# Start-up load order with PE warm-up matmuls, one shared PSUM pool, and a rewritten final layer norm in a two-layer hybrid trunk

A Trainium2 kernel in Tile, reviewed for correctness before it was run.

## The reference

~~~python
import math
import jax
import jax.numpy as jnp
from jax import lax
import numpy as np
D_MODEL = 1024
BATCH = 1
SEQ = 256
DEPTH = 2
DEC_BATCH = 1
DEC_SEQ = 32
PAST_LEN = 512
CHUNK = 64
N_META = 16
H_RET = 4
DK_RET = D_MODEL // 8
DV_RET = 2 * DK_RET
H_SB = 8
D_SB = D_MODEL // 8
Q_BLOCK = 128
POOL_WINDOWS = (2, 4, 8, 16)
N_POOL_GROUPS = 4
D_POOL = D_MODEL
DG_POOL = D_POOL // N_POOL_GROUPS
POOL_BUF = max(POOL_WINDOWS) - 1
N_BRANCH = 3
D_BRANCH = D_MODEL
D_FF = ((8 * D_MODEL // 3 + 127) // 128) * 128
ROPE_BASE = 10000.0
LN_EPS = 1e-5
ALPHA = (2 * DEPTH) ** 0.25
BETA = (8 * DEPTH) ** -0.25
IN_SPLITS = (H_RET * DK_RET, H_RET * DK_RET, H_RET * DV_RET, H_RET * DV_RET,
             H_SB * D_SB, H_SB * D_SB, H_SB * D_SB, D_POOL, N_BRANCH * D_MODEL)
D_IN = sum(IN_SPLITS)
kernel_name = 'hybrid_retention_stickbreak_pool_stream'
def layer_norm(x, g, b):
    xf = x.astype(jnp.float32)
    mu = xf.mean(-1, keepdims=True)
    var = jnp.square(xf - mu).mean(-1, keepdims=True)
    return ((xf - mu) * lax.rsqrt(var + LN_EPS) * g + b).astype(x.dtype)
def head_norm(x, g):
    xf = x.astype(jnp.float32)
    mu = xf.mean(-1, keepdims=True)
    var = jnp.square(xf - mu).mean(-1, keepdims=True)
    return ((xf - mu) * lax.rsqrt(var + LN_EPS) * g).astype(x.dtype)
def swiglu(x, w_up, w_down):
    gate, up = jnp.split(x @ w_up, 2, axis=-1)
    return (jax.nn.silu(gate) * up) @ w_down
def rotary(x, pos0):
    T = x.shape[1]
    half = x.shape[-1] // 2
    inv_freq = ROPE_BASE ** (-jnp.arange(half, dtype=jnp.float32) / half)
    ang = (pos0 + jnp.arange(T, dtype=jnp.float32))[:, None] * inv_freq[None, :]
    cos = jnp.cos(ang)[None, :, None, :]
    sin = jnp.sin(ang)[None, :, None, :]
    xf = x.astype(jnp.float32)
    x1, x2 = xf[..., :half], xf[..., half:]
    return jnp.concatenate([x1 * cos - x2 * sin, x2 * cos + x1 * sin], axis=-1)
def retention_log_decay():
    return jnp.log1p(-jnp.exp(jnp.linspace(math.log(1.0 / 32), math.log(1.0 / 512), H_RET,
                                           dtype=jnp.float32)))
def retention(q, k, v, s0):
    B, T, H, _ = q.shape
    L = min(CHUNK, T)
    n = T // L
    lg = retention_log_decay()
    i = jnp.arange(L, dtype=jnp.float32)
    diff = i[:, None] - i[None, :]
    d_intra = jnp.where(diff >= 0, jnp.exp(lg[:, None, None] * jnp.maximum(diff, 0.0)), 0.0)
    d_q = jnp.exp(lg[None, :] * (i[:, None] + 1.0))
    d_k = jnp.exp(lg[None, :] * (L - 1.0 - i[:, None]))
    d_c = jnp.exp(lg * L)
    def chunks(a):
        return a.astype(jnp.float32).reshape(B, n, L, H, a.shape[-1]).transpose(1, 0, 2, 3, 4)
    def step(s, xs):
        qc, kc, vc = xs
        att = jnp.einsum('blhk,bmhk->bhlm', qc, kc) * d_intra[None]
        o = (jnp.einsum('bhlm,bmhv->blhv', att, vc)
             + jnp.einsum('blhk,bhkv->blhv', qc, s) * d_q[None, :, :, None])
        s = s * d_c[None, :, None, None] + jnp.einsum('bmhk,bmhv->bhkv', kc * d_k[None, :, :, None], vc)
        return s, o
    s, o = lax.scan(step, s0.astype(jnp.float32), (chunks(q), chunks(k), chunks(v)))
    o = o.transpose(1, 0, 2, 3, 4).reshape(B, T, H, v.shape[-1])
    return o.astype(v.dtype), s.astype(s0.dtype)
def stick_breaking(q, k_all, v_all, q_start):
    B, T, H, D = q.shape
    S = k_all.shape[1]
    qb = min(Q_BLOCK, T)
    nb = T // qb
    scale = D ** -0.5
    key_idx = jnp.arange(S)
    q_blocks = q.reshape(B, nb, qb, H, D).transpose(1, 0, 2, 3, 4)
    def block(args):
        qblk, b = args
        z = jnp.einsum('bqhd,bshd->bhqs', qblk, k_all, preferred_element_type=jnp.float32) * scale
        q_idx = q_start + b * qb + jnp.arange(qb)
        visible = (key_idx[None, :] < q_idx[:, None])[None, None]
        log_stay = jnp.where(visible, jax.nn.log_sigmoid(-z), 0.0)
        later = lax.cumsum(log_stay, axis=3, reverse=True) - log_stay
        w = jnp.where(visible, jnp.exp(jax.nn.log_sigmoid(z) + later), 0.0)
        return jnp.einsum('bhqs,bshd->bqhd', w.astype(v_all.dtype), v_all,
                          preferred_element_type=jnp.float32).astype(v_all.dtype)
    out = lax.map(block, (q_blocks, jnp.arange(nb)))
    return out.transpose(1, 0, 2, 3, 4).reshape(B, T, H, D)
def pool_mixer(u, buf, mix_w, scale):
    B, T, C = u.shape
    Lb = buf.shape[1]
    z = jnp.concatenate([buf, u], axis=1)
    csum = jnp.concatenate([jnp.zeros((B, 1, C), jnp.float32),
                            jnp.cumsum(z.astype(jnp.float32), axis=1)], axis=1)
    idx = Lb + jnp.arange(T)
    hi = csum[:, Lb + 1:]
    uf = u.astype(jnp.float32)
    parts = []
    for g, w in enumerate(POOL_WINDOWS):
        sl = slice(g * DG_POOL, (g + 1) * DG_POOL)
        lo = jnp.maximum(idx + 1 - w, 0)
        cnt = jnp.minimum(idx + 1, w).astype(jnp.float32)
        parts.append((hi[..., sl] - csum[:, lo, sl]) / cnt[None, :, None] - uf[..., sl])
    pooled = jnp.stack(parts, axis=2).astype(u.dtype)
    mixed = jnp.einsum('btgc,gcd->btgd', pooled, mix_w).reshape(B, T, C) * scale
    return mixed, z[:, -POOL_BUF:]
def trunk_layer(h, past_k, past_v, s0, pool_buf, pos0, lp):
    (w_in, ret_g, pool_w, pool_scale, w_branch, w_out,
     up1, down1, up2, down2, ln_g, ln_b) = lp
    B, T, _ = h.shape
    h = layer_norm(ALPHA * h + 0.5 * swiglu(h, up1, down1), ln_g[0], ln_b[0])
    points = np.cumsum(IN_SPLITS)[:-1].tolist()
    q_r, k_r, v_r, g_r, q_s, k_s, v_s, u, gates = jnp.split(h @ w_in, points, axis=-1)
    q_r = rotary(q_r.reshape(B, T, H_RET, DK_RET), pos0)
    k_r = rotary(k_r.reshape(B, T, H_RET, DK_RET), pos0) * (DK_RET ** -0.5)
    o_r, s_new = retention(q_r, k_r, v_r.reshape(B, T, H_RET, DV_RET), s0)
    o_r = head_norm(o_r, ret_g).reshape(B, T, H_RET * DV_RET) * jax.nn.silu(g_r)
    k_s = k_s.reshape(B, T, H_SB, D_SB)
    v_s = v_s.reshape(B, T, H_SB, D_SB)
    k_all = jnp.concatenate([past_k, k_s], axis=1)
    v_all = jnp.concatenate([past_v, v_s], axis=1)
    o_s = stick_breaking(q_s.reshape(B, T, H_SB, D_SB), k_all, v_all, past_k.shape[1])
    o_s = o_s.reshape(B, T, H_SB * D_SB)
    o_p, buf_new = pool_mixer(u, pool_buf, pool_w, pool_scale)
    branch = jnp.stack([o_r, o_s, o_p], axis=2)
    proj_b = jnp.einsum('btnc,ncd->btnd', branch, w_branch)
    gate = jax.nn.sigmoid(gates.reshape(B, T, N_BRANCH, D_MODEL))
    mix = (gate * proj_b).sum(axis=2) @ w_out
    h = layer_norm(ALPHA * h + mix, ln_g[1], ln_b[1])
    h = layer_norm(ALPHA * h + 0.5 * swiglu(h, up2, down2), ln_g[2], ln_b[2])
    return h, (k_s, v_s, s_new, buf_new)
def setup_inputs(seed: int = 0) -> dict:
    key = jax.random.key(seed)
    ks = jax.random.split(key, 20)
    f32 = jnp.float32
    nrm = lambda k, shape: jax.random.normal(k, shape, f32)
    return {
        'x_prompt': nrm(ks[0], (BATCH, SEQ, D_MODEL)),
        'x_sample': nrm(ks[1], (DEC_BATCH, DEC_SEQ, D_MODEL)),
        'cache_sb_k': nrm(ks[2], (DEPTH, DEC_BATCH, PAST_LEN, H_SB, D_SB)),
        'cache_sb_v': nrm(ks[3], (DEPTH, DEC_BATCH, PAST_LEN, H_SB, D_SB)),
        'state_ret': 0.5 * nrm(ks[4], (DEPTH, DEC_BATCH, H_RET, DK_RET, DV_RET)),
        'state_pool': nrm(ks[5], (DEPTH, DEC_BATCH, POOL_BUF, D_POOL)),
        'meta_tokens': nrm(ks[6], (N_META, D_MODEL)),
        'w_in': nrm(ks[7], (DEPTH, D_MODEL, D_IN)) * D_MODEL ** -0.5,
        'ret_norm_g': 1.0 + 0.1 * nrm(ks[8], (DEPTH, H_RET, DV_RET)),
        'pool_mix_w': nrm(ks[9], (DEPTH, N_POOL_GROUPS, DG_POOL, DG_POOL)) * DG_POOL ** -0.5,
        'pool_scale': 1.0 + 0.1 * nrm(ks[10], (DEPTH, D_POOL)),
        'w_branch': nrm(ks[11], (DEPTH, N_BRANCH, D_BRANCH, D_MODEL)) * (D_BRANCH ** -0.5 * BETA),
        'w_out': nrm(ks[12], (DEPTH, D_MODEL, D_MODEL)) * (D_MODEL ** -0.5 * BETA),
        'ffn1_up': nrm(ks[13], (DEPTH, D_MODEL, 2 * D_FF)) * D_MODEL ** -0.5,
        'ffn1_down': nrm(ks[14], (DEPTH, D_FF, D_MODEL)) * (D_FF ** -0.5 * BETA),
        'ffn2_up': nrm(ks[15], (DEPTH, D_MODEL, 2 * D_FF)) * D_MODEL ** -0.5,
        'ffn2_down': nrm(ks[16], (DEPTH, D_FF, D_MODEL)) * (D_FF ** -0.5 * BETA),
        'ln_g': 1.0 + 0.1 * nrm(ks[17], (DEPTH, 3, D_MODEL)),
        'ln_b': 0.02 * nrm(ks[18], (DEPTH, 3, D_MODEL)),
    }
def reference(x_prompt, x_sample, cache_sb_k, cache_sb_v, state_ret, state_pool, meta_tokens,
              w_in, ret_norm_g, pool_mix_w, pool_scale, w_branch, w_out,
              ffn1_up, ffn1_down, ffn2_up, ffn2_down, ln_g, ln_b):
    dt = meta_tokens.dtype
    B = x_prompt.shape[0]
    bc = lambda a: jnp.broadcast_to(a, (B,) + a.shape[1:])
    h_meta = meta_tokens[None]
    h_p = x_prompt
    h_s = x_sample
    pk_l, pv_l, ps_l, pb_l = [], [], [], []
    sk_l, sv_l, ss_l, sb_l = [], [], [], []
    for l in range(DEPTH):
        lp = (w_in[l], ret_norm_g[l], pool_mix_w[l], pool_scale[l], w_branch[l], w_out[l],
              ffn1_up[l], ffn1_down[l], ffn2_up[l], ffn2_down[l], ln_g[l], ln_b[l])
        empty_kv = jnp.zeros((1, 0, H_SB, D_SB), dt)
        h_meta, (mk, mv, ms, mbuf) = trunk_layer(
            h_meta, empty_kv, empty_kv, jnp.zeros((1, H_RET, DK_RET, DV_RET), dt),
            jnp.zeros((1, 0, D_POOL), dt), 0, lp)
        h_p, (pk, pv, ps, pbuf) = trunk_layer(
            h_p, bc(mk), bc(mv), bc(ms), bc(mbuf), N_META, lp)
        h_s, (sk, sv, ss, sbuf) = trunk_layer(
            h_s, cache_sb_k[l], cache_sb_v[l], state_ret[l], state_pool[l], N_META + PAST_LEN, lp)
        pk_l.append(jnp.concatenate([bc(mk), pk], axis=1))
        pv_l.append(jnp.concatenate([bc(mv), pv], axis=1))
        ps_l.append(ps)
        pb_l.append(pbuf)
        sk_l.append(sk)
        sv_l.append(sv)
        ss_l.append(ss)
        sb_l.append(sbuf)
    new_sb_k_prompt = jnp.stack(pk_l)
    new_sb_v_prompt = jnp.stack(pv_l)
    new_ret_prompt = jnp.stack(ps_l)
    new_pool_prompt = jnp.stack(pb_l)
    new_sb_k_sample = jnp.stack(sk_l)
    new_sb_v_sample = jnp.stack(sv_l)
    new_ret_sample = jnp.stack(ss_l)
    new_pool_sample = jnp.stack(sb_l)
    return (h_p, h_s, new_sb_k_prompt, new_sb_v_prompt, new_ret_prompt, new_pool_prompt,
            new_sb_k_sample, new_sb_v_sample, new_ret_sample, new_pool_sample)
_drawn_inputs = setup_inputs
def setup_inputs(seed=0):
    import zlib
    import numpy as np
    out = dict(_drawn_inputs(seed))
    spreads = {}
    factors = {'cache_sb_k': 7.931,
     'cache_sb_v': 3.026,
     'state_pool': 3.698,
     'ret_norm_g': 6.93,
     'pool_scale': 4.793}
    for name, (base, spread) in spreads.items():
        noise = np.random.default_rng([zlib.crc32(name.encode()), seed]).standard_normal(out[name].shape)
        drawn = base * np.exp(spread * noise) if base else spread * noise
        out[name] = jnp.asarray(drawn.astype(out[name].dtype))
    for name, factor in factors.items():
        out[name] = (out[name] * factor).astype(out[name].dtype)
    return out
~~~

## The kernel before

This version passed the check below.

Parts that the change does not touch are left out, as marked.

~~~python
import math
from contextlib import ExitStack
import numpy as np
import concourse.bass as bass
import concourse.tile as tile
from concourse import mybir
from concourse._compat import with_exitstack
F32 = mybir.dt.float32
F32R = mybir.dt.float32r
AF = mybir.ActivationFunctionType
ALU = mybir.AluOpType
D = 1024
KD = 8
SEQ = 256
DEPTH = 2
SMP = 32
PAST = 512
META = 16
MP = META + SEQ
T = MP + SMP
HR = 4
DV = 256
HS = 8
POOLB = 15
DFF = 2816
KF = DFF // 128
EPS = 1e-5
ALPHA = (2 * DEPTH) ** 0.25
EPS_S = EPS / (ALPHA * ALPHA)
SCALE = 128.0 ** -0.5
TW = T + 2
UCHUNKS = 16
TPD = 8
NRAW = 5
AHEAD = 3
TPB = 8
NT_T = 16
LN_SET, SIG_SET, SILU_SET = "natural_log_exp_and_others", "sigmoid_and_others", "silu_and_others"
NT_W = 7
LEAD, LEAD_K = 3, (range(0, 6), range(6, KD))
FIRST, FIRST_K = 2, (range(0, 2), range(2, 4), range(4, KD))
def weight_tiles(l):
    out = []
    def chunk(name, pre, ks, n):
        for k in ks:
            out.append((name, pre, k, n))
    def product(name, ns, first=False):
        n, parts = (FIRST, FIRST_K) if first else (LEAD, LEAD_K)
        for ks in parts:
            for i in ns[:n]:
                chunk(name, (l,), ks, i)
        for i in ns[n:]:
            chunk(name, (l,), range(KD), i)
    ups = [i for j in range(KF) for i in (j, KF + j)]
    product("ffn1_up", ups, l == 0)
    for n in range(KD):
        chunk("ffn1_down", (l,), range(KF), n)
    product("w_in", [base + 4 * g + i for g in range(2) for base in (32, 40, 24) for i in range(4)])
    for n in range(24):
# ... lines 60 to 80 left out
POOL_GROUPS = (3, 2, 1, 0)
POOL_ORDER = tuple(2 * g + i for g in POOL_GROUPS for i in range(2))
def tables():
    t = {}
    t["ident"] = np.eye(128, dtype=np.float32)
    t["ones"] = np.full((128, 128), 1.0 / 1024, np.float32)
    i = np.arange(128)
# ... lines 88 to 137 left out
TABLES, GAMMA32 = tables()
TAB_OFF = {}
_o = 0
for _k, _v in TABLES.items():
    TAB_OFF[_k] = (_o, _v.shape[1:])
    _o += int(np.prod(_v.shape[1:]))
TAB_W = _o
VEC_RG, VEC_PS = 96, 112
VEC_W = 128
@with_exitstack
def trunk(ctx, tc, xT, wts, kc_d, vc_d, s0_d, sp_d, vec_d, tab_d, y_d, kv_d, ret_d, pool_d):
    nc = tc.nc
    PSUM = bass.MemoryType.PSUM
    const = ctx.enter_context(tc.tile_pool(name="const", bufs=1))
    quad = ctx.enter_context(tc.tile_pool(name="quad", bufs=20))
    wraw = ctx.enter_context(tc.tile_pool(name="wraw", bufs=NRAW))
    whl = ctx.enter_context(tc.tile_pool(name="whl", bufs=4))
    tmp = ctx.enter_context(tc.tile_pool(name="tmp", bufs=2))
    psd = ctx.enter_context(tc.tile_pool(name="psd", bufs=3, space=PSUM))
    psa = ctx.enter_context(tc.tile_pool(name="psa", bufs=5, space=PSUM))
    V, A, G, PE, SP = nc.vector, nc.scalar, nc.gpsimd, nc.tensor, nc.sync
    def newquad(name, dt=F32):
        return quad.tile([128, 4, TW], dt, tag="q", name=name)
    def pair(name):
        return [newquad(f"{name}{i}") for i in range(2)]
    def pair_r(name):
        return ([newquad(f"{name}h{i}", F32R) for i in range(2)],
                [newquad(f"{name}l{i}", F32R) for i in range(2)])
    def t304(name, dt=F32):
        return tmp.tile([128, T], dt, tag="t", name=name, bufs=NT_T)
    def t560(name, dt=F32):
        return tmp.tile([128, 576], dt, tag="w", name=name, bufs=NT_W)
    def pa():
        return psa.tile([128, 512], F32, tag="a", name="pa")
    def tt(e, out, a, b, op):
        e.tensor_tensor(out=out, in0=a, in1=b, op=op)
    def stt(e, out, a, s, b, op0, op1):
        e.scalar_tensor_tensor(out=out, in0=a, scalar=s, in1=b, op0=op0, op1=op1)
    def act(out, in_, f=AF.Copy, **kw):
        A.activation(out, in_, f, **kw)
    tab = const.tile([128, TAB_W], F32, name="tab")
    vec = const.tile([128, VEC_W], F32, name="vec")
    onesr = const.tile([128, 2, 128], F32R, name="onesr")
    ym = [const.tile([128, 2, 4, 32], F32, name=f"ym{i}") for i in range(2)]
    def TB(k):
        o, s = TAB_OFF[k]
        ap = tab[:, o:o + int(np.prod(s))]
        if len(s) == 2:
            ap = ap.rearrange("p (a b) -> p a b", a=s[0])
        return ap
    ident = TB("ident")
    ntiles = wts.shape[0] * TPD
    raws, his, los = {}, {}, {}
    state = {"raw": 0, "blk": 0, "pos": 0}
    def fetch(i):
        if i < wts.shape[0]:
            raws[i] = wraw.tile([128, TPD * 128], F32, tag="raw", name="raw")
            SP.dma_start(out=raws[i], in_=wts[i])
    def prep_hi(b):
        if b * TPB < ntiles:
            hi = whl.tile([128, TPB * 128], F32R, tag="hi", name="whi", bufs=AHEAD + 2)
            act(hi, raws[b])
            his[b] = hi
    def prep_lo(b):
        if b * TPB < ntiles:
            lo = whl.tile([128, TPB * 128], F32R, tag="lo", name="wlo", bufs=AHEAD + 1)
            tt(V, lo, raws[b], his[b].bitcast(F32), ALU.subtract)
            los[b] = lo
            raws.pop(b)
            fetch(b + NRAW)
    def begin(h, hl):
        A.preload_act_table_set(SILU_SET)
        for i in range(2):
            raws[i] = wraw.tile([128, TPD * 128], F32, tag="raw", name="raw")
        parts = ((0, 0, 2, (0, 2)), (0, 2, 4, None), (0, 4, 8, (2, 4)), (1, 0, 4, (4, 6)), (1, 4, 8, (6, 8)))
        for i, a, b, x in parts:
            SP.dma_start(out=raws[i][:, a * 128:b * 128], in_=wts[i, :, a * 128:b * 128])
            if x:
                q = slice(x[0] % 4, x[0] % 4 + 2)
                SP.dma_start(out=h[x[0] // 4][:, q, 0:T], in_=xT[x[0] // 4, :, q])
        for i in range(2, NRAW):
            fetch(i)
        for i in range(2):
            his[i] = whl.tile([128, TPB * 128], F32R, tag="hi", name="whi", bufs=AHEAD + 2)
            los[i] = whl.tile([128, TPB * 128], F32R, tag="lo", name="wlo", bufs=AHEAD + 1)
        for i, a, b, x in parts:
            p = slice(a * 128, b * 128)
            act(his[i][:, p], raws[i][:, p])
            tt(V, los[i][:, p], raws[i][:, p], his[i][:, p].bitcast(F32), ALU.subtract)
            for n in range(*(x or (0, 0))):
                split(hl[0][n // 4][:, n % 4, 0:T], hl[1][n // 4][:, n % 4, 0:T], h[n // 4][:, n % 4, 0:T])
        for i in range(2):
            raws.pop(i)
            fetch(NRAW + i)
        prep_hi(2)
        state["blk"] = 2
    def wtile():
        p = state["pos"]
        state["pos"] += 1
        b = p // TPB
        while state["blk"] <= b + AHEAD:
            prep_hi(state["blk"] + 1)
            prep_lo(state["blk"])
            state["blk"] += 1
        his.pop(b - 1, None)
        los.pop(b - 1, None)
        hi, lo = his[b], los[b]
        o = (p % TPB) * 128
        return hi[:, o:o + 128], lo[:, o:o + 128]
    side = []
# ... lines 248 to 257 left out
    def defer(n, fn):
        later.append([n, fn])
    def flush_later():
        for e in list(later):
# ... lines 262 to 267 left out
                later.remove(e)
                e[1]()
    stages = []
    def start(gen):
        try:
            next(gen)
            stages.append(gen)
        except StopIteration:
            pass
    def advance():
        for g in list(stages):
            try:
                next(g)
            except StopIteration:
                stages.remove(g)
    def settle():
        while stages:
            advance()
    def dense(xs, c0, c1=T, pool=None, nside=2):
        pump(nside)
        tick()
        ps = pa() if pool == "a" else psd.tile([128, 512], F32, tag="d", name="pd")
        n = len(xs)
        o = ps[:, c0:c1]
        for k, (xh, xl) in enumerate(xs):
            wh, wl = wtile()
            PE.matmul(o, wh, xh[:, c0:c1], start=(k == 0), stop=False)
            PE.matmul(o, wh, xl[:, c0:c1], start=False, stop=False)
            PE.matmul(o, wl, xh[:, c0:c1], start=False, stop=(k == n - 1))
        advance()
        return ps
    def dense_lead(specs, parts, between=None):
        out = []
        for p, ks in enumerate(parts):
            for i, (xs, c0, c1, pool) in enumerate(specs):
                if p == 0:
                    pump(2)
                    tick()
                    out.append(pa() if pool == "a" else psd.tile([128, 512], F32, tag="d", name="pd"))
                o = out[i][:, c0:c1]
                for k in ks:
                    (xh, xl), (wh, wl) = xs[k], wtile()
                    PE.matmul(o, wh, xh[:, c0:c1], start=(k == 0), stop=False)
                    PE.matmul(o, wh, xl[:, c0:c1], start=False, stop=False)
                    PE.matmul(o, wl, xh[:, c0:c1], start=False, stop=(k == len(xs) - 1))
                if p == len(parts) - 1:
                    advance()
            if p == 0 and between:
                between()
        return out
    def hl_list(hl, n):
        return [(hl[0][k // 4][:, k % 4], hl[1][k // 4][:, k % 4]) for k in range(n)]
    def split(hi, lo, src, e=None):
        act(hi, src)
        tt(e or V, lo, src, hi.bitcast(F32), ALU.subtract)
    def rstd0(y, var, eps_i):
        act(y, var, AF.Ln, bias=TB("eps")[:, eps_i:eps_i + 1])
        act(y, y, AF.Exp, scale=-0.5)
    def rstd1(y, t, var, eps_i):
        tt(V, t, y, y, ALU.mult)
        stt(V, t, var, (EPS_S, EPS)[eps_i], t, ALU.add, ALU.mult)
        V.tensor_scalar(out=t, in0=t, scalar1=-0.5, scalar2=1.5, op0=ALU.mult, op1=ALU.add)
        tt(V, y, y, t, ALU.mult)
    def copy_to(dst, x, b):
        if b is None:
            act(dst, x)
        else:
            act(dst, x, AF.Identity, bias=b)
    def silu_to(dst, x, b):
        if b is None:
            act(dst, x, AF.Silu)
        else:
            act(dst, x, AF.Silu, bias=b)
    def mul_to(dst, x, b, y):
        if b is None:
            tt(V, dst, y, x, ALU.mult)
        else:
            stt(V, dst, x, b, y, ALU.add, ALU.mult)
    def split_t(x):
        n = x.shape[-1]
        hi, lo = t304("st_hi", F32R)[:, 0:n], t304("st_lo", F32R)[:, 0:n]
        split(hi, lo, x)
        return hi, lo
    def mean(i, parts, c):
        p = pa()
        PE.matmul(p[:, c], onesr[:, i], parts[0], start=True, stop=False)
        PE.matmul(p[:, c], onesr[:, i], parts[1], start=False, stop=True)
        return p
    class Norm:
        def __init__(self, h, c0, gi, final=False, acts=None):
            self.h, self.c0, self.gi, self.final, self.acts = h, c0, gi, final, acts
            self.c = slice(c0, T)
            self.gb = vec[:, gi * 16:gi * 16 + 16].rearrange("p (n t) -> p n t", t=2)
            self.s, self.q, self.ready = t304("lns"), t304("lnq"), False
            A.preload_act_table_set(LN_SET)
            self.pending, self.lead, self.used = [], [], 0
            if not final:
                self.un = pair_r("un")
                for i in range(2):
                    gb = self.gb[:, 4 * i:4 * i + 4]
                    hi, lo = self.un[0][i][:, :, T:TW], self.un[1][i][:, :, T:TW]
                    act(hi, gb)
                    tt(V, lo, gb, hi.bitcast(F32), ALU.subtract)
        def r(self, n):
            return self.h[n // 4][:, n % 4, self.c]
        def chunk(self, n, ps, scale):
            c, r = self.c, self.r(n)
            stt(V, r, ps[:, c], scale, r, ALU.mult, ALU.add)
            if n == 1:
                self.s0 = t304("ln0", F32R)
                tt(G, self.s0[:, c], self.r(0), r, ALU.add)
            elif n == 2:
                p = pa()
                PE.matmul(p[:, c], onesr[:, 0], self.s0[:, c], start=True, stop=True)
                self.piv = t304("lnp")
                act(self.piv[:, c], p[:, c])
            elif n == 3:
                for i in range(4, KD):
                    tt(G, self.r(i), self.r(i), self.piv[:, c], ALU.subtract)
            for i in {3: (0, 1), 4: (2, 3, 4)}.get(n, (n,) if n > 4 else ()):
                start(self.centre(i))
        def centre(self, n):
            c, r = self.c, self.r(n)
            e = V if n >= 6 else G
            if n < 4:
                tt(V, r, r, self.piv[:, c], ALU.subtract)
            if not self.final:
                hi, lo, g = self.un[0][n // 4][:, n % 4, c], self.un[1][n // 4][:, n % 4, c], self.gb[:, n, 0:1]
                act(hi, r, AF.Copy, scale=g)
            sq = t304("sq") if n else self.q
            act(sq[:, c], r, AF.Square)
            if self.final and n == KD - 1:
                self.sq = sq
                return
            if n == 1:
                tt(e, self.s[:, c], self.r(0), r, ALU.add)
            elif n:
                tt(e, self.s[:, c], self.s[:, c], r, ALU.add)
            yield
            if not self.final:
                stt(V, lo, r, g, hi.bitcast(F32), ALU.mult, ALU.subtract)
            if n:
                tt(e, self.q[:, c], self.q[:, c], sq[:, c], ALU.add)
        def stats(self, p1, p2):
            c = self.c
            self.nm, self.var, self.rs, self.rt = t304("lnn"), t304("lnv"), t304("rs_y"), t304("rs_t")
            nm, v = self.nm[:, c], self.var[:, c]
            act(v, p1[:, c], AF.Square)
            V.tensor_scalar(out=nm, in0=p1[:, c], scalar1=-1.0, scalar2=None, op0=ALU.mult)
            tt(V, v, p2[:, c], v, ALU.subtract)
            rstd0(self.rs[:, c], v, 0)
            if not self.final:
                A.preload_act_table_set(self.acts)
        def newton(self):
            c = self.c
            rstd1(self.rs[:, c], self.rt[:, c], self.var[:, c], 0)
        def run(self):
            c = self.c
            parts = [split_t(x[:, c]) for x in (self.s, self.q)]
            yield
            self.stats(*[mean(1, p, c) for p in parts])
            yield
            self.newton()
            self.ready = True
            self.hl = pair_r("hn")
            yield
            yield
            for n in range(KD + 2):
                if n < KD:
                    self.scale(n)
                if 1 <= n <= KD:
                    r, gb = self.r(n - 1), self.gb[:, n - 1]
                    act(r, r, AF.Identity, scale=gb[:, 0:1], bias=gb[:, 1:2])
                    act(self.hl[0][(n - 1) // 4][:, (n - 1) % 4, self.c], r)
                if n >= 2:
                    i, j = (n - 2) // 4, (n - 2) % 4
                    hi, lo = self.hl[0][i][:, j, self.c], self.hl[1][i][:, j, self.c]
                    tt(V, lo, self.r(n - 2), hi.bitcast(F32), ALU.subtract)
                yield
        def scale(self, n):
            r = self.r(n)
            tt(G, r, r, self.nm[:, self.c], ALU.add)
            tt(G, r, r, self.rs[:, self.c], ALU.mult)
        def finish(self):
            c = self.c
            p1, p2 = pa(), pa()
            one = TB("ones")
            PE.matmul(p1[:, c], one, self.s[:, c], start=True, stop=False)
            PE.matmul(p2[:, c], one, self.q[:, c], start=True, stop=False)
            PE.matmul(p1[:, c], one, self.r(KD - 1), start=False, stop=True)
            PE.matmul(p2[:, c], one, self.sq[:, c], start=False, stop=True)
            self.stats(p1, p2)
            for n in range(KD):
                tt(G if n in (2, 5) else V, self.r(n), self.r(n), self.nm[:, c], ALU.add)
            self.newton()
            for n in range(KD):
                r, gb = self.r(n), self.gb[:, n]
                tt(G if n in (3, 5) else V, r, r, self.rs[:, c], ALU.mult)
                if n in (1, 6, 7):
                    V.tensor_scalar(out=r, in0=r, scalar1=gb[:, 0:1], scalar2=gb[:, 1:2], op0=ALU.mult, op1=ALU.add)
                else:
                    act(r, r, AF.Identity, scale=gb[:, 0:1], bias=gb[:, 1:2])
                if n % 2:
                    m = n % 4 - 1
                    SP.dma_start(out=y_d[n // 4, :, m:m + 2], in_=self.h[n // 4][:, m:m + 2, META:T])
        def value(self, ps, c0):
            c = slice(c0, T)
            cc = tmp.tile([128, 2], F32, tag="cc", name="cc", bufs=7)
            V.tensor_copy(cc, ps[:, T:TW])
            t = t304("un")
            stt(V, t[:, c], self.nm[:, c], cc[:, 0:1], ps[:, c], ALU.mult, ALU.add)
            tt(G, t[:, c], t[:, c], self.rs[:, c], ALU.mult)
            return t, cc[:, 1:2]
        def begin(self):
            self.gen = self.run()
            next(self.gen)
        def dense(self, c0, epi):
            i = self.used
            self.used += 1
            if i >= UCHUNKS:
                ps = dense(hl_list(self.hl, KD), c0)
                start(epi(ps, None))
                return
            if i < LEAD:
                self.lead.append((c0, epi))
                if i == LEAD - 1:
                    specs = [(hl_list(self.un, KD), o, TW, None) for o, _ in self.lead]
                    self.pending += [(p, o, e) for p, (o, e) in zip(dense_lead(specs, LEAD_K, self.begin), self.lead)]
                    next(self.gen)
                    side.insert(0, self.gen)
                return
            ps = dense(hl_list(self.un, KD), c0, TW, pool="a" if i in (3, 4, 5) else None)
            self.pending.append((ps, c0, epi))
            if i == UCHUNKS - 1:
                while self.gen in side:
                    pump(1)
            k = 0
            while self.ready and self.pending and (k < 2 or i == UCHUNKS - 1):
                p, o, e = self.pending.pop(0)
                start(e(*self.value(p, o)))
                k += 1
    class Plain:
        def __init__(self, hl):
            self.hl, self.lead = hl, []
        def dense(self, c0, epi):
            if len(self.lead) < FIRST:
                self.lead.append(epi)
                if len(self.lead) == FIRST:
                    specs = [(hl_list(self.hl, KD), c0, T, None)] * FIRST
                    for p, e in zip(dense_lead(specs, FIRST_K), self.lead):
                        start(e(p, None))
                return
            start(epi(dense(hl_list(self.hl, KD), c0), None))
    def ffn(h, src, gi, c0, final, acts):
        c = slice(c0, T)
        nq = (KF + 3) // 4
        sh = [newquad(f"sh{i}", F32R) for i in range(nq)]
        sl = [newquad(f"sl{i}", F32R) for i in range(nq)]
        def gate(box):
            def epi(x, b):
                sg = t304("sg")
                if b is not None:
                    yield
                silu_to(sg[:, c], x[:, c], b)
                box.append(sg)
            return epi
        def up(box, j):
            def epi(x, b):
# ... lines 536 to 542 left out
                yield
                tt(G if b is None else V, lo, sg[:, c], hi.bitcast(F32), ALU.subtract)
            return epi
        for j in range(KF):
            box = []
            src.dense(c0, gate(box))
            src.dense(c0, up(box, j))
        settle()
        ss = [(sh[k // 4][:, k % 4], sl[k // 4][:, k % 4]) for k in range(KF)]
        nrm = Norm(h, c0, gi, final, acts)
        for n in range(KD):
            pr = dense(ss, c0)
            nrm.chunk(n, pr, 0.5 / ALPHA)
        settle()
        return nrm
    def sb_load(l, g):
        kc = [newquad("kc") for _ in range(2)]
        vc = [newquad("vc") for _ in range(2)]
        for i in range(2):
            SP.dma_start(out=kc[i].rearrange("p a b -> p (a b)")[:, 0:1024], in_=kc_d[l, 2 * g + i])
            SP.dma_start(out=vc[i].rearrange("p a b -> p (a b)")[:, 0:1024], in_=vc_d[l, 2 * g + i])
        return kc, vc
    def flat(q):
        return q.rearrange("p a b -> p (a b)")
    def v_transposes(vs, i, vt, vm):
        p = pa()
        for k in range(4):
            o = 16 + 128 * (k % 2)
            PE.transpose(p[:, k * 128:k * 128 + 128], vs[:, i - 1 + k // 2, o:o + 128], ident)
        act(flat(vt)[:, (i - 1) * 256:(i + 1) * 256], p)
        if i == 3:
            few = t304("few")[:, 0:256]
            for k, o in enumerate((0, 272)):
                act(few[:, k * 128:k * 128 + 128].rearrange("p (a b) -> p a b", a=4), vs[:, :, o:o + 32])
            defer(3, lambda: few_transposes(few, vm))
    def few_transposes(few, vm):
        p = pa()
        for k in range(2):
            PE.transpose(p[:, k * 128:k * 128 + 128], few[:, k * 128:k * 128 + 128], ident)
        V.tensor_copy(vm, p[:, 0:256])
    def sb_group(l, g, c0, ks, qs, kc, vc, vt, vm, oh, ol):
        meta = c0 == 0
        W = 416
# ... lines 586 to 590 left out
        def scores(i):
# ... lines 592 to 594 left out
            X, Y = t560("X"), t560("Y")
# ... lines 596 to 605 left out
        def turn(i):
            Y = Ys.pop(i)
# ... lines 608 to 632 left out
        X, Y = t560("X"), t560("Y")
# ... lines 634 to 705 left out
    def rotary(dst, c0, scale=None):
        def epi(ps, b):
            c = slice(c0, T)
            cos, sin = TB("rot")[:, 0, c], TB("rot")[:, 1, c]
# ... lines 710 to 730 left out
    def ret_head(l, c0, h, qr, kr, vt, s0, od, var):
# ... lines 732 to 751 left out
        qd = tmp.tile([128, SMP], F32, tag="qd", name="qd")
# ... lines 753 to 799 left out
        act(var[:, h, c], pv[:, c])
    def ret_finish(c0, od, var, gs, oh, ol):
        c = slice(c0, T)
        y = newquad("rsy")
# ... lines 804 to 821 left out
    def inter(a, b):
        gens = [a, b]
        while gens:
# ... lines 825 to 829 left out
            yield
    def ret_all(l, c0, qr, kr, vtr, s0, od, var, gs, rh, rl):
        for k in range(2):
            yield from inter(*[ret_head(l, c0, 2 * k + i, qr, kr, vtr, s0, od, var) for i in range(2)])
        for i in range(2):
            rh.append(newquad("rh", F32R))
            rl.append(newquad("rl", F32R))
        yield from ret_finish(c0, od, var, gs, rh, rl)
    def pool_chunk(l, n, ps, sp, pl, ph, plo, np_, c0):
        g = n // 2
        w = 2 ** (g + 1)
        u = t560("pu")
        G.memset(u[:, 0:16], 0.0)
        act(u[:, 16:288], ps[:, 0:272])
        act(u[:, 304:336], ps[:, 272:304])
        act(u[:, 288:304], sp[:, n])
        act(np_[:, :, n], ps[:, 256:320].rearrange("p (a b) -> p a b", a=2)[:, :, 1:16])
        a = t560("pw0")
        b = t560("pw1")
        src, dsts, st = u, [a, b], 1
        lo = 0
        for k in range(g + 1):
            d = dsts[k % 2]
            lo2 = lo + st
            tt(G, d[:, lo2:336], src[:, lo2:336], src[:, lo2 - st:336 - st], ALU.add)
            src, st, lo = d, st * 2, lo2
        if c0 == 0:
            tt(G, src[:, 16:32], src[:, 16:32], TB("corr")[:, g], ALU.mult)
        pd = t304("pd")
        def rest():
            stt(V, pd[:, c0:272], src[:, 16 + c0:288], 1.0 / w, u[:, 16 + c0:288], ALU.mult, ALU.subtract)
            stt(V, pd[:, 272:304], src[:, 304:336], 1.0 / w, u[:, 304:336], ALU.mult, ALU.subtract)
            c = slice(c0, T)
            split(ph[n // 4][:, n % 4, c], plo[n // 4][:, n % 4, c], pd[:, c])
        defer(3, rest)
    def branch(b, hl, br, c0, mix, mhl):
        c = slice(c0, T)
        bs = hl_list(br, KD)
        def fin(n, gt, pp):
            m = mix[n // 4][:, n % 4, c]
# ... lines 870 to 873 left out
            late = mhl is not None and n == KD - 1
            if not late:
                yield
            tt(V if late else G, m, m, gt[:, c], ALU.add)
            if mhl is not None:
                if not late:
                    yield
                hi, lo = mhl[0][n // 4][:, n % 4, c], mhl[1][n // 4][:, n % 4, c]
                act(hi, m)
                if not late:
                    yield
                tt(V, lo, m, hi.bitcast(F32), ALU.subtract)
        for n in range(KD):
            pg = dense(hl, c0)
            gt = t304("gt")
            act(gt[:, c], pg[:, c], AF.Sigmoid)
            start(fin(n, gt, dense(bs, c0)))
    with tc.manual_schedule():
        h, hl = pair("x"), pair_r("x")
        begin(h, hl)
        defer(6, lambda: SP.dma_start(out=vec, in_=vec_d))
        defer(9, lambda: SP.dma_start(out=tab, in_=tab_d))
        G.memset(onesr[:, 0].bitcast(F32), 1.0 / 256)
        G.memset(onesr[:, 1].bitcast(F32), 1.0 / 1024)
        for y in ym:
            G.memset(y, 0.0)
        src = Plain(hl)
        for l in range(DEPTH):
            last = l == DEPTH - 1
            c0 = META if last else 0
            c = slice(c0, T)
            nrm = ffn(h, src, l * 3, 0, False, SIG_SET)
            oh, ol = [], []
            for g in range(2):
                kc, vc = sb_load(l, g)
                ks, vs, qs = newquad("ks"), newquad("vs"), newquad("qs")
                vt = newquad("vt")
                vm = tmp.tile([128, 256], F32, tag="vm", name="vm")
                def k_epi(i, ks=ks, g=g):
                    def epi(x, b):
                        if b is not None:
                            yield
                        copy_to(ks[:, i, 0:T], x[:, 0:T], b)
                        if i == 3:
                            defer(3, lambda: SP.dma_start(out=kv_d[l, 0, g], in_=ks[:, :, 0:T]))
                    return epi
                def v_epi(i, vs=vs, vt=vt, vm=vm, g=g):
                    def epi(x, b):
# ... lines 922 to 926 left out
                        if i == 3:
                            defer(3, lambda: SP.dma_start(out=kv_d[l, 1, g], in_=vs[:, :, 0:T]))
                    return epi
                def q_epi(i, qs=qs):
# ... lines 931 to 935 left out
                for i in range(4):
                    nrm.dense(0, k_epi(i))
                for i in range(4):
                    nrm.dense(0, v_epi(i))
                for i in range(4):
                    nrm.dense(c0, q_epi(i))
                oh.append(newquad("oh", F32R))
                ol.append(newquad("ol", F32R))
                def sb_tasks(g=g, ks=ks, qs=qs, kc=kc, vc=vc, vt=vt, vm=vm):
                    settle()
                    side.append(sb_group(l, g, c0, ks, qs, kc, vc, vt, vm, oh[g], ol[g]))
                defer(4 - 3 * g, sb_tasks)
            xs = hl_list(nrm.hl, KD)
            qr, kr = newquad("qr"), newquad("kr")
            for i in range(HR):
                nrm.dense(c0, rotary(qr[:, i], c0))
            for i in range(HR):
                nrm.dense(0, rotary(kr[:, i], 0, SCALE))
            vr = pair("vr")
            vtr = ([newquad("vtrh", F32R) for _ in range(2)], [newquad("vtrl", F32R) for _ in range(2)],
                   newquad("vtrc"))
            s0 = newquad("s0")
            SP.dma_start(out=flat(s0)[:, 0:1024], in_=s0_d[l])
            for j in range(KD):
                p = dense(xs, 0)
                act(vr[j // 4][:, j % 4, 0:T], p[:, 0:T])
                defer(2, lambda j=j: vr_transposes(vr, j, vtr))
            gs = pair("gs")
            for j in range(KD):
                p = dense(xs, c0)
                sg = t304("sg")
                act(sg[:, c], p[:, c], AF.Sigmoid)
                rg = vec[:, VEC_RG + l * 8 + j:VEC_RG + l * 8 + j + 1]
                stt(V, gs[j // 4][:, j % 4, c], p[:, c], rg, sg[:, c], ALU.mult, ALU.mult)
            drain()
            od = pair("od")
            var = newquad("var")
            rh, rl = [], []
            side.append(ret_all(l, c0, qr, kr, vtr, s0, od, var, gs, rh, rl))
            mix = pair("mix")
            branch(1, xs, (oh, ol), c0, mix, None)
            settle()
            sp = tmp.tile([128, 8, 16], F32, tag="spool", name="spool", bufs=1)
            SP.dma_start(out=sp, in_=sp_d[l])
            np_ = tmp.tile([128, 2, 8, POOLB], F32, tag="npool", name="npool", bufs=1)
            ph, plo = pair_r("pl")
            for n in POOL_ORDER:
                p = dense(xs, 0)
                pool_chunk(l, n, p, sp, None, ph, plo, np_, c0)
            defer(4, lambda np_=np_: SP.dma_start(out=pool_d[l], in_=np_))
            drain()
            branch(0, xs, (rh, rl), c0, mix, None)
            oph, opl = pair_r("op")
            for g in POOL_GROUPS:
                ps2 = [(ph[(2 * g + k) // 4][:, (2 * g + k) % 4], plo[(2 * g + k) // 4][:, (2 * g + k) % 4])
                       for k in range(2)]
                for i in range(2):
                    n = 2 * g + i
                    p = dense(ps2, c0, pool="a" if i else None)
                    s = vec[:, VEC_PS + l * 8 + n:VEC_PS + l * 8 + n + 1]
                    hi, lo = oph[n // 4][:, n % 4, c], opl[n // 4][:, n % 4, c]
                    act(hi, p[:, c], AF.Copy, scale=s)
                    stt(V, lo, p[:, c], s, hi.bitcast(F32), ALU.mult, ALU.subtract)
            mhl = pair_r("mx")
            branch(2, xs, (oph, opl), c0, mix, mhl)
            settle()
            ms = hl_list(mhl, KD)
            nrm = Norm(h, c0, l * 3 + 1, acts=SILU_SET)
            for n in range(KD):
                p = dense(ms, c0)
                nrm.chunk(n, p, 1.0 / ALPHA)
            settle()
            src = ffn(h, nrm, l * 3 + 2, c0, last, SILU_SET)
        flush_later()
        src.finish()
def kernel(**inputs):
    import concourse.bacc as bacc
    from concourse.bass_utils import run_bass_kernel_spmd
    a = {k: np.asarray(v) for k, v in inputs.items()}
    x = np.concatenate([a["meta_tokens"], a["x_prompt"][0], a["x_sample"][0]], 0)
    xT = x.T.reshape(2, 4, 128, T).transpose(0, 2, 1, 3)
    tiles = [t for l in range(DEPTH) for t in weight_tiles(l)]
    wts = np.empty((len(tiles) // TPD, 128, TPD, 128), np.float32)
    for i, (name, pre, k, n) in enumerate(tiles):
        wts[i // TPD, :, i % TPD] = a[name][pre][k * 128:k * 128 + 128, n * 128:n * 128 + 128]
    wts = wts.reshape(len(tiles) // TPD, 128, TPD * 128)
    kc = a["cache_sb_k"][:, 0].reshape(DEPTH, PAST, 4, 2, 128).transpose(0, 2, 4, 3, 1).reshape(DEPTH, 4, 128, 1024)
    vc = (a["cache_sb_v"][:, 0].reshape(DEPTH, 4, 128, 4, 2, 128).transpose(0, 3, 2, 4, 1, 5)
# ... lines 1024 to 1030 left out
    tab = np.concatenate([v.reshape(128, -1) for v in TABLES.values()], 1)
    arrays = {"xT": xT, "wts": wts, "kc": kc, "vc": vc, "s0": s0, "sp": sp, "vec": vec, "tab": tab}
    arrays = {"in_" + k: np.ascontiguousarray(v, dtype=v.dtype) for k, v in arrays.items()}
    outs = {"out_y": (2, 128, 4, T - META), "out_kv": (DEPTH, 2, 2, 128, 4, T),
            "out_ret": (DEPTH, HR, 128, 512), "out_pool": (DEPTH, 128, 2, 8, POOLB)}
    nc = bacc.Bacc("TRN2", target_bir_lowering=False, num_devices=1)
    args = [nc.dram_tensor(k, v.shape, mybir.dt.from_np(v.dtype), kind="ExternalInput").ap()
            for k, v in arrays.items()]
    args += [nc.dram_tensor(k, s, F32, kind="ExternalOutput").ap() for k, s in outs.items()]
    with tile.TileContext(nc) as tc:
        trunk(tc, *args)
    r = run_bass_kernel_spmd(nc, [arrays], core_ids=[0]).results[0]
# ... lines 1043 to 1045 left out
    ret_p = ret[..., 0, :].reshape(DEPTH, 1, HR, 128, 2, 128).transpose(0, 1, 2, 5, 4, 3).reshape(DEPTH, 1, HR, 128, DV)
    pool = r["out_pool"].transpose(2, 0, 4, 3, 1).reshape(2, DEPTH, 1, POOLB, D)
    return tuple(np.ascontiguousarray(v) for v in (
        y[None, :SEQ], y[None, SEQ:], kv[0][:, :, :MP], kv[1][:, :, :MP], ret_p, pool[0],
        kv[0][:, :, MP:], kv[1][:, :, MP:], ret[..., 1, :], pool[1]))
~~~

## The change

The change shortens both ends of the kernel. At the start, the first product is cut into five finer K slices, so the first matmuls need only one activation chunk and two weight tiles. A dozen throwaway matmuls on a constant tile run while those loads are in flight, to wake the PE clock. The two PSUM pools (3 and 5 banks) become one pool of 8. The last layer norm centres half of its chunks with identity matmuls into PSUM and the other half with one broadcast VectorE add, which takes GpSimd off the tail.

~~~diff
--- before.py
+++ after.py
@@ -37,9 +37,9 @@
 NT_T = 16
 LN_SET, SIG_SET, SILU_SET = "natural_log_exp_and_others", "sigmoid_and_others", "silu_and_others"
 NT_W = 7
 LEAD, LEAD_K = 3, (range(0, 6), range(6, KD))
-FIRST, FIRST_K = 2, (range(0, 2), range(2, 4), range(4, KD))
+FIRST, FIRST_K = 2, (range(0, 1), range(1, 2), range(2, 4), range(4, 6), range(6, KD))
 def weight_tiles(l):
     out = []
     def chunk(name, pre, ks, n):
         for k in ks:
@@ -152,10 +152,9 @@
     quad = ctx.enter_context(tc.tile_pool(name="quad", bufs=20))
     wraw = ctx.enter_context(tc.tile_pool(name="wraw", bufs=NRAW))
     whl = ctx.enter_context(tc.tile_pool(name="whl", bufs=4))
     tmp = ctx.enter_context(tc.tile_pool(name="tmp", bufs=2))
-    psd = ctx.enter_context(tc.tile_pool(name="psd", bufs=3, space=PSUM))
-    psa = ctx.enter_context(tc.tile_pool(name="psa", bufs=5, space=PSUM))
+    ps8 = ctx.enter_context(tc.tile_pool(name="ps8", bufs=8, space=PSUM))
     V, A, G, PE, SP = nc.vector, nc.scalar, nc.gpsimd, nc.tensor, nc.sync
     def newquad(name, dt=F32):
         return quad.tile([128, 4, TW], dt, tag="q", name=name)
     def pair(name):
@@ -167,9 +166,11 @@
         return tmp.tile([128, T], dt, tag="t", name=name, bufs=NT_T)
     def t560(name, dt=F32):
         return tmp.tile([128, 576], dt, tag="w", name=name, bufs=NT_W)
     def pa():
-        return psa.tile([128, 512], F32, tag="a", name="pa")
+        return ps8.tile([128, 512], F32, tag="p", name="pa")
+    def pd():
+        return ps8.tile([128, 512], F32, tag="p", name="pd")
     def tt(e, out, a, b, op):
         e.tensor_tensor(out=out, in0=a, in1=b, op=op)
     def stt(e, out, a, s, b, op0, op1):
         e.scalar_tensor_tensor(out=out, in0=a, scalar=s, in1=b, op0=op0, op1=op1)
@@ -208,25 +209,28 @@
     def begin(h, hl):
         A.preload_act_table_set(SILU_SET)
         for i in range(2):
             raws[i] = wraw.tile([128, TPD * 128], F32, tag="raw", name="raw")
-        parts = ((0, 0, 2, (0, 2)), (0, 2, 4, None), (0, 4, 8, (2, 4)), (1, 0, 4, (4, 6)), (1, 4, 8, (6, 8)))
-        for i, a, b, x in parts:
-            SP.dma_start(out=raws[i][:, a * 128:b * 128], in_=wts[i, :, a * 128:b * 128])
-            if x:
-                q = slice(x[0] % 4, x[0] % 4 + 2)
-                SP.dma_start(out=h[x[0] // 4][:, q, 0:T], in_=xT[x[0] // 4, :, q])
+        parts = [(ks, FIRST * ks[0], FIRST * (ks[-1] + 1)) for ks in FIRST_K]
+        for ks, a, b in parts:
+            q = slice(ks[0] % 4, ks[-1] % 4 + 1)
+            SP.dma_start(out=h[ks[0] // 4][:, q, 0:T], in_=xT[ks[0] // 4, :, q])
+            p = slice(a % TPB * 128, (b - 1) % TPB * 128 + 128)
+            SP.dma_start(out=raws[a // TPB][:, p], in_=wts[a // TPB, :, p])
         for i in range(2, NRAW):
             fetch(i)
+        warm = pa()
+        for _ in range(12):
+            PE.matmul(warm[:, 0:256], onesr[:, 0], onesr.rearrange("p a b -> p (a b)"), start=True, stop=True)
         for i in range(2):
             his[i] = whl.tile([128, TPB * 128], F32R, tag="hi", name="whi", bufs=AHEAD + 2)
             los[i] = whl.tile([128, TPB * 128], F32R, tag="lo", name="wlo", bufs=AHEAD + 1)
-        for i, a, b, x in parts:
-            p = slice(a * 128, b * 128)
+        for ks, a, b in parts:
+            i, p = a // TPB, slice(a % TPB * 128, (b - 1) % TPB * 128 + 128)
+            for n in ks:
+                split(hl[0][n // 4][:, n % 4, 0:T], hl[1][n // 4][:, n % 4, 0:T], h[n // 4][:, n % 4, 0:T])
             act(his[i][:, p], raws[i][:, p])
             tt(V, los[i][:, p], raws[i][:, p], his[i][:, p].bitcast(F32), ALU.subtract)
-            for n in range(*(x or (0, 0))):
-                split(hl[0][n // 4][:, n % 4, 0:T], hl[1][n // 4][:, n % 4, 0:T], h[n // 4][:, n % 4, 0:T])
         for i in range(2):
             raws.pop(i)
             fetch(NRAW + i)
         prep_hi(2)
@@ -282,12 +286,12 @@
                 stages.remove(g)
     def settle():
         while stages:
             advance()
-    def dense(xs, c0, c1=T, pool=None, nside=2):
+    def dense(xs, c0, c1=T, nside=2):
         pump(nside)
         tick()
-        ps = pa() if pool == "a" else psd.tile([128, 512], F32, tag="d", name="pd")
+        ps = pd()
         n = len(xs)
         o = ps[:, c0:c1]
         for k, (xh, xl) in enumerate(xs):
             wh, wl = wtile()
@@ -298,13 +302,13 @@
         return ps
     def dense_lead(specs, parts, between=None):
         out = []
         for p, ks in enumerate(parts):
-            for i, (xs, c0, c1, pool) in enumerate(specs):
+            for i, (xs, c0, c1) in enumerate(specs):
                 if p == 0:
                     pump(2)
                     tick()
-                    out.append(pa() if pool == "a" else psd.tile([128, 512], F32, tag="d", name="pd"))
+                    out.append(pd())
                 o = out[i][:, c0:c1]
                 for k in ks:
                     (xh, xl), (wh, wl) = xs[k], wtile()
                     PE.matmul(o, wh, xh[:, c0:c1], start=(k == 0), stop=False)
@@ -447,24 +451,41 @@
         def scale(self, n):
             r = self.r(n)
             tt(G, r, r, self.nm[:, self.c], ALU.add)
             tt(G, r, r, self.rs[:, self.c], ALU.mult)
+        def wide(self, x):
+            return x[:, self.c].unsqueeze(1).to_broadcast([128, 4, T - self.c0])
         def finish(self):
             c = self.c
             p1, p2 = pa(), pa()
             one = TB("ones")
             PE.matmul(p1[:, c], one, self.s[:, c], start=True, stop=False)
+            PE.matmul(p1[:, c], one, self.r(KD - 1), start=False, stop=True)
             PE.matmul(p2[:, c], one, self.q[:, c], start=True, stop=False)
-            PE.matmul(p1[:, c], one, self.r(KD - 1), start=False, stop=True)
             PE.matmul(p2[:, c], one, self.sq[:, c], start=False, stop=True)
-            self.stats(p1, p2)
-            for n in range(KD):
-                tt(G if n in (2, 5) else V, self.r(n), self.r(n), self.nm[:, c], ALU.add)
+            self.nm, self.var, self.rs, self.rt = t304("lnn"), t304("lnv"), t304("rs_y"), t304("rs_t")
+            nm, v = self.nm[:, c], self.var[:, c]
+            V.tensor_scalar(out=nm, in0=p1[:, c], scalar1=-1.0, scalar2=None, op0=ALU.mult)
+            act(v, nm, AF.Square)
+            tt(V, v, p2[:, c], v, ALU.subtract)
+            rstd0(self.rs[:, c], v, 0)
+            h0 = self.h[0][:, :, c]
+            tt(V, h0, h0, self.wide(self.nm), ALU.add)
+            cen = []
+            for n in range(4, KD):
+                p = pa()
+                PE.matmul(p[:, c], ident, self.r(n), start=True, stop=False)
+                PE.matmul(p[:, c], ident, nm, start=False, stop=True)
+                cen.append(p)
             self.newton()
             for n in range(KD):
                 r, gb = self.r(n), self.gb[:, n]
-                tt(G if n in (3, 5) else V, r, r, self.rs[:, c], ALU.mult)
-                if n in (1, 6, 7):
+                if n >= 4:
+                    tt(V, r, cen[n - 4][:, c], self.rs[:, c], ALU.mult)
+                elif n % 2 == 0:
+                    two = self.h[0][:, n:n + 2, c]
+                    tt(V, two, two, self.rs[:, c].unsqueeze(1).to_broadcast([128, 2, T - self.c0]), ALU.mult)
+                if n > 5:
                     V.tensor_scalar(out=r, in0=r, scalar1=gb[:, 0:1], scalar2=gb[:, 1:2], op0=ALU.mult, op1=ALU.add)
                 else:
                     act(r, r, AF.Identity, scale=gb[:, 0:1], bias=gb[:, 1:2])
                 if n % 2:
@@ -490,14 +511,14 @@
                 return
             if i < LEAD:
                 self.lead.append((c0, epi))
                 if i == LEAD - 1:
-                    specs = [(hl_list(self.un, KD), o, TW, None) for o, _ in self.lead]
+                    specs = [(hl_list(self.un, KD), o, TW) for o, _ in self.lead]
                     self.pending += [(p, o, e) for p, (o, e) in zip(dense_lead(specs, LEAD_K, self.begin), self.lead)]
                     next(self.gen)
                     side.insert(0, self.gen)
                 return
-            ps = dense(hl_list(self.un, KD), c0, TW, pool="a" if i in (3, 4, 5) else None)
+            ps = dense(hl_list(self.un, KD), c0, TW)
             self.pending.append((ps, c0, epi))
             if i == UCHUNKS - 1:
                 while self.gen in side:
                     pump(1)
@@ -512,9 +533,9 @@
         def dense(self, c0, epi):
             if len(self.lead) < FIRST:
                 self.lead.append(epi)
                 if len(self.lead) == FIRST:
-                    specs = [(hl_list(self.hl, KD), c0, T, None)] * FIRST
+                    specs = [(hl_list(self.hl, KD), c0, T)] * FIRST
                     for p, e in zip(dense_lead(specs, FIRST_K), self.lead):
                         start(e(p, None))
                 return
             start(epi(dense(hl_list(self.hl, KD), c0), None))
@@ -888,14 +909,14 @@
             gt = t304("gt")
             act(gt[:, c], pg[:, c], AF.Sigmoid)
             start(fin(n, gt, dense(bs, c0)))
     with tc.manual_schedule():
+        for i, v in enumerate((1.0 / 256, 1.0 / 1024)):
+            G.memset(onesr[:, i].bitcast(F32), v)
         h, hl = pair("x"), pair_r("x")
         begin(h, hl)
         defer(6, lambda: SP.dma_start(out=vec, in_=vec_d))
         defer(9, lambda: SP.dma_start(out=tab, in_=tab_d))
-        G.memset(onesr[:, 0].bitcast(F32), 1.0 / 256)
-        G.memset(onesr[:, 1].bitcast(F32), 1.0 / 1024)
         for y in ym:
             G.memset(y, 0.0)
         src = Plain(hl)
         for l in range(DEPTH):
@@ -990,9 +1011,9 @@
                 ps2 = [(ph[(2 * g + k) // 4][:, (2 * g + k) % 4], plo[(2 * g + k) // 4][:, (2 * g + k) % 4])
                        for k in range(2)]
                 for i in range(2):
                     n = 2 * g + i
-                    p = dense(ps2, c0, pool="a" if i else None)
+                    p = dense(ps2, c0)
                     s = vec[:, VEC_PS + l * 8 + n:VEC_PS + l * 8 + n + 1]
                     hi, lo = oph[n // 4][:, n % 4, c], opl[n // 4][:, n % 4, c]
                     act(hi, p[:, c], AF.Copy, scale=s)
                     stt(V, lo, p[:, c], s, hi.bitcast(F32), ALU.mult, ALU.subtract)
~~~

## The check

The check is the build for the chip, then a run in the instruction-level simulator with its race detector on. The run must end, and the outputs must be finite and agree with the reference within bounds. The ways it can end:

A. it passes
B. a data race: two accesses to the same memory (SBUF, PSUM or DRAM) that nothing orders, a PSUM bank conflict among them
C. a semaphore race: a wait that different increments can meet, or an increment or clear that is not ordered with a wait and can change what the wait sees
D. deadlock or hang: instructions wait on each other for ever, whether the build finds the cycle, the simulator stops, or the run times out
E. NaN or inf turns up in an output or on the way
F. wrong values: finite, but they differ from the reference by more than the check allows
G. a read of memory that was never written or still holds another tile's data, or an access out of bounds
H. the build refuses the kernel: no space, an operand or instruction that the hardware rules do not allow, or a check of the builder such as low-precision accumulation
I. the chip stops the program with an error

## The review, before the run

**First-product order.** `FIRST_K` now has parts of 1, 1, 2, 2 and 2 chunks. With `FIRST` = 2, `parts` gives tile ranges 0–2, 2–4, 4–8, 8–12 and 12–16.
- `slice(a % TPB * 128, (b - 1) % TPB * 128 + 128)` maps these to tiles 0–2, 2–4 and 4–8 of raw 0, then 0–4 and 4–8 of raw 1. No range crosses a raw tile, and all 16 are covered.
- `q` takes chunk slots 0, 1, 2–3 of `h[0]`, then 0–1, 2–3 of `h[1]`. All eight chunks are loaded and split.
- The host packs with the same `FIRST_K` in `weight_tiles`. `dense_lead` consumes part, then output, then k, which is the packing order.
- `wtile` still advances 0..15, so the hi (5), lo (4) and raw (5) slot counts do not move.

**Warm-up.** Both halves of `onesr` are memset before `begin`, so the 256 moving columns are initialised. Both operands are F32R, and the values are exact powers of two. `warm[:, 0:256]` fits one bank, each matmul has `start=True, stop=True`, and nobody reads it. PE runs the twelve in order, and the slot frees after the last write.

**PSUM pool: the place that deserves the least trust.** Eight tiles of 512 fp32 are eight 2 KiB banks, all of PSUM (the Trainium skill, "PSUM — Partial Sum Buffer").
- The old version never had more than 3 live `d` tiles and 5 live `a` tiles in emission order, so the sum at any first write was at most 8. Lifetimes outside `begin` and `finish` are unchanged, and slots come from a free pool, so sharing cannot exceed 8.
- The busiest visible stretch is `Norm.dense`: three lead tiles, two mean tiles, then chunks 3, 4 and 5. That is eight even if nothing were released. In fact the two mean tiles are last read in `stats`, before chunk 3, and `pending` drains two per call once `ready` is set.
- `finish` allocates p1, p2 and four `cen` tiles, which makes six.
- `pd = t304("pd")` in `pool_chunk` is local and does not shadow the new `pd()` for `dense`.
- All visible callers drop the `pool` argument, and the spec tuples have three fields on both sides. Unshown code that named the old pools would break, but the two old `psd.tile` calls shown are both replaced.

**Final norm.** Here `c0` = 16, so rows are 288 columns.
- p1 gets `s` plus chunk 7, and p2 gets `q` plus `sq` of chunk 7. This matches `centre`, which returns early on the last chunk.
- `nm` is minus the mean. Squaring it gives the same variance term as before.
- Chunks 0–3 get `h0 + wide(nm)`, shape [128, 4, 288] on both sides, fully overlapped in place.
- Chunks 4–7 get `ident` times r, then `ident` times `nm`, accumulated in fp32 in their own bank. `start` is on the first matmul only.
- `rs` multiplies pairs 0–1 and 2–3 at even n, and each of chunks 4–7 from its `cen`. Every chunk is centred and scaled exactly once before its affine.
- The multiply reads one PSUM operand and one SBUF operand. The overwrite of `r(n)` follows the identity matmul through the `cen` dependence.
- Output DMAs at n = 1, 3, 5, 7 follow both affines of their pair. Tile generates those waits from the tile accesses.
- Ln, Exp, Square and Identity were already used here under the same preloaded set.

**Other.** GpSimd touches no PSUM. No SBUF tile is added. Numerics stay fp32 in the tail, and the first product keeps its K order. The broadcast form `unsqueeze(1).to_broadcast(...)` is ordinary step-0 addressing; only builder acceptance is a small doubt.

Chances: A 88%, B 2%, C 1%, D 3%, E 1%, F 2%, G 1%, H 2%, I 0%.

Forecast: A

## The result

The version passed the check. It also gave the right result on a Trainium2 chip.

## Which parts matter

Each of these was run through the same check:

- the change without its part at lines 451 to 466 (from `def finish(self):`) of the kernel before: passed the check

## Why

The risky places are the shared PSUM pool, the warm-up matmuls, the shared packing order and the new tail. The version passed the check and gave the right result on a chip. The change without its rewrite of `finish` also passed, so both tails work beside the new pool and the new start.

**PSUM.** `ps8` has `bufs=8` and each tile is `[128, 512]` F32, one bank. The old pools held 3 and 5, also eight.
- In `Norm.dense` three lead tiles are open when `run` allocates its two mean tiles, and `stats` reads those before its `yield`. The step after it sets `self.ready = True`.
- From then on, each call pops up to two pending tiles, and the call with `i == UCHUNKS - 1` pops all that remain. `value` reads its PSUM tile at once with `V.tensor_copy(cc, ps[:, T:TW])` and the `stt`.
- `finish` takes p1, p2 and four `cen` tiles, six in all.

If eight tiles still had readers later in the code when a ninth was first written, that write would have had to wait for a release later in the code, which the build can find as a deadlock (not run). `pump` and most of `sb_group` are left out, so their counts rest on the old version's pass and on this one.

**Interleaved groups.** For the first product `dense_lead` keeps two accumulation groups open through five parts. The Trainium skill, "PSUM — Partial Sum Buffer", says a first matmul clears the written-bits of its whole bank in the quadrants it writes. Each output has its own bank, so neither group clears the other. Two narrower groups packed into one bank and interleaved in this order would lose partial sums (not run).

**Warm-up.** The loop over `G.memset(onesr[:, i].bitcast(F32), v)` now stands before `begin(h, hl)`. With the memsets left after `begin`, as in the old code, the twelve matmuls would have read unwritten `onesr`, which the simulator fills with NaN (not run). Nothing reads `warm`.

**Packing.** `weight_tiles`, `begin` and `dense_lead` all use `FIRST_K`. The tile ranges are 0–2, 2–4, 4–8, 8–12 and 12–16, so no part crosses a raw tile or the `h[0]`/`h[1]` boundary. A part `range(2, 5)` would give a=4 and b=10, hence the backwards slice 512 to 256, and tiles left unloaded (not run).

**Tail.** With `c0` = 16 the broadcast add has shape [128, 4, 288] on both sides.
- Chunks 0–3 are centred by that add. Chunks 4–7 are centred by `ident` times `r(n)` plus `ident` times `nm`, with `start=True` on the first matmul only.
- The multiply that overwrites `r(n)` for n ≥ 4 reads `cen[n - 4]`. That dependence places it after the matmuls that read the old `r(n)`, those of p1 included.
- In `finish` each chunk is centred once and multiplied by `rs` once before its affine. Dropping the `n % 2 == 0` guard would have scaled chunks 1 and 2 a second time, and at n = 3 the slice `n:n + 2` would have run past the four slots of `h[0]` (not run).

The one partial run does not isolate the pool, the warm-up or the finer cuts. No time is given, so whether any of it is faster is open.

## On a chip

The result states that this version also gave the right result on a Trainium2 chip, so correctness there is shown for that run. A simulator pass leaves open whether the warm-up reaches the faster PE clock: the Trainium skill, "TensorE: Matmul & The Clock Gate", describes a free-running window of about 3.4 µs of activity. No timing of the twelve matmuls is shown.

## The review in hindsight

The forecast was right. The deciding step was the PSUM count: eight one-bank tiles replace 3 + 5, the mean tiles are last read in `stats` before chunk 3, and `pending` drains up to two per call once `ready` is set, with the rest taken at `i == UCHUNKS - 1`. The second useful step was noticing that both halves of `onesr` are now memset before `begin`, which closes the uninitialised read in the warm-up. The ranges for the five `FIRST_K` parts were worked out with numbers and hold.

One step was thinner than it read. "The old version never had more than 3 live `d` tiles and 5 live `a` tiles" can rest only on the old pool sizes and the old version's pass, since `vr_transposes` and most of `sb_group` and `ret_head` are left out and cannot be counted. The inference agrees with the result.

The review also did not state why the two interleaved groups in `dense_lead` are safe over more parts. Each has its own full-bank tile, so no first matmul clears the other's written-bits.

## What to carry to other kernels

When two PSUM pools are merged into one tag, recount the live tiles at each first write in code order, and find the last reader that frees each. When a throwaway or early instruction is moved ahead, check that the writes of its operands moved ahead of it too. When a cut of the K dimension is shared by host packing, loads and the matmul loop, work out every range and check that none crosses a tile boundary.
